# A change to a kernel

A Trainium2 kernel in raw Bass. Each change is traced through the code before it is run; then its result is given, and at the end why.

## The inputs

From the reference program:

~~~python
D_MODEL = 1024
BATCH = 1
SEQ = 256
DEPTH = 1
HEAD_DIM = 64
BRANCH_WIDTH = D_MODEL // 2
N_BRANCHES = 4
N_HEADS = BRANCH_WIDTH // HEAD_DIM
SSM_HEADS = N_HEADS
SSM_GROUPS = 2
SSM_STATE = 128
SSM_CONV = 4
SSM_CHUNK = 256
SSM_BC = SSM_GROUPS * SSM_STATE
SSM_CONV_DIM = BRANCH_WIDTH + 2 * SSM_BC
MOBA_BLOCK = 256
MOBA_TOPK = 3
MOBA_Q_CHUNK = 64
FOX_Q_BLOCK = 128
SWA_WINDOW = 128
SWA_KV_HEADS = 2
REL_BUCKETS = 32
REL_MAX_EXACT = REL_BUCKETS // 2
REL_MAX_DISTANCE = 1024
N_BIAS_HEADS = 2 * N_HEADS
D_FF = 256 * math.ceil(8 * D_MODEL / 3 / 256)
NORM_EPS = 1e-6
SPLIT_SIZES = (
    BRANCH_WIDTH,
    SSM_CONV_DIM,
    SSM_HEADS,
    3 * BRANCH_WIDTH,
    3 * BRANCH_WIDTH,
    N_HEADS,
    BRANCH_WIDTH,
    2 * SWA_KV_HEADS * HEAD_DIM,
    N_BRANCHES * D_MODEL,
)
D_IN_PROJ = sum(SPLIT_SIZES)
SPLIT_POINTS = [int(v) for v in np.cumsum(SPLIT_SIZES)[:-1]]
CHUNK = 64
Q_BLOCK = 128
N_MIX_HEADS = D_MODEL // HEAD_DIM
RWKV_DECAY_LORA = 64
def setup_inputs(seed=0):
    out = dict(first_inputs(seed))
    for name, value in second_inputs(seed + 1).items():
        if name != "x":
            out[name + "_2"] = value
    return out
def setup_inputs(seed=0):
    import zlib
    import numpy as np
    out = dict(_drawn_inputs(seed))
    spreads = {}
    factors = {'conv_b': 3.3,
     'sinks': 2.795,
     'rwkv_w2_2': 6.622,
     'rwkv_a0_2': 4.159,
     'rwkv_k_k_2': 118.866,
     'rwkv_k_a_2': 3.15,
     'rwkv_gn_g_2': 15.496,
     'rwkv_gn_b_2': 39.949,
     'mla_q_norm_g_2': 8.0,
     'mla_kv_norm_g_2': 8.0,
     'mla_q_qk_g_2': 8.0,
     'mla_k_qk_g_2': 8.0,
     'gdn_o_norm_g_2': 13.124,
     'ln_ffn_g_2': 3.564,
     'rwkv_r_k_2': 4.069}
    for name, (base, spread) in spreads.items():
        noise = np.random.default_rng([zlib.crc32(name.encode()), seed]).standard_normal(out[name].shape)
        drawn = base * np.exp(spread * noise) if base else spread * noise
        out[name] = jnp.asarray(drawn.astype(out[name].dtype))
    for name, factor in factors.items():
        out[name] = (out[name] * factor).astype(out[name].dtype)
    return out
~~~

## The kernel

This version passes the check below. Parts that the changes do not touch are left out, as marked.

~~~python
from contextlib import ExitStack
import concourse.bass as bass
from concourse import mybir
F32 = mybir.dt.float32
F32R = mybir.dt.float32r
I32 = mybir.dt.int32
ALU = mybir.AluOpType
ACT = mybir.ActivationFunctionType
AX_X = mybir.AxisListType.X
P = 128
S = 256
TT = S // P
D = 1024
KD = D // P
HD = 64
NH = 8
BW = 512
EPS = 1e-6
# ... lines 19 to 44 left out
JOBS += [("out1", i, j) for i in range(2) for j in range(2)]
JOBS += [("ffn1", i, j) for i in range(FF1_CHUNKS) for j in range(2)]
JOBS += [("in2", i, j) for i in range(7) for j in range(3 if i == 3 else 2)]
JOBS += [("out2", i, j) for i in range(2) for j in range(2)]
JOBS += [("ffn2", i, j) for i in range(FF2_CHUNKS) for j in range(2)]
JOB_AT = {j: k for k, j in enumerate(JOBS)}
SPLIT = ("in1", "branch", "out1", "ffn1", "down1", "out2", "ffn2", "down2")
PIECE = 2048
PIECES = [(n, i, j) for n, i, w in CHUNKS if n in SPLIT for j in range(-(-w // PIECE))]
PIECE_AT = {p: k for k, p in enumerate(PIECES)}
# ... lines 55 to 62 left out
def columns(table):
    at, out = 0, {}
    for name, n in table:
        out[name] = (at, at + n)
        at += n
    return out, at
# ... lines 69 to 72 left out
UNITS = [(b, h) for b in (2, 0, 1, 3) for h in range(NH)]
# ... lines 74 to 76 left out
def weight_slots(kind, index):
    k = CHUNK_AT[kind, index]
    return k % NRING, k // NRING + 1
TOKEN_CHUNKS = [("in1", 5), ("in1", 9), ("in1", 10), ("out1", 0), ("out1", 1), ("out2", 0), ("out2", 1)]
def pieces_before(kind, index, j, counted):
    return sum(1 for p in PIECES[:PIECE_AT[kind, index, j] + 1] if p[0] in counted)
def norm_fills(n):
    return [(("norm", n, b), b) for b in range(4)]
def ring(names, banks, start=0):
    return [(name, banks[(start + k) % len(banks)]) for k, name in enumerate(names)]
HIGH = [4, 5, 6, 7]
ALL8 = [4, 5, 6, 7, 0, 1, 2, 3]
FILLS = [(("table",), 4)] + norm_fills(0)
FILLS += [(("dt_T",), 5), (("xs_T", 0), 6), (("xs_T", 1), 7), (("cb", 0), 4), (("cb", 1), 5)]
FILLS += [(("y_T", i, b), 4 + 2 * (i % 2) + b) for i in range(4) for b in range(2)]
FILLS += [(("mix_T", b), 4 + b) for b in range(4)]
FILLS += norm_fills(1) + [(("down1", b), 4 + b) for b in range(4)]
FILLS += norm_fills(2)
FILLS += ring([("mla_ss",), ("lora", 0), ("lora", 1), ("lora", 2), ("lora", 3), ("rw_g", 0), ("rw_g", 1),
# ... lines 96 to 118 left out
FILLS += ring(MATS + inverse_names("rw") + SOLVE_RW + POST_RW
              + GDN_MATS + inverse_names("gd") + SOLVE_G, ALL8)
FILLS += norm_fills(3) + [(("down2", b), 4 + b) for b in range(4)]
FILL_AT = {name: k for k, (name, _) in enumerate(FILLS)}
FILL_USES = []
_seen = [0] * 8
for _name, _b in FILLS:
    FILL_USES.append(_seen[_b])
    _seen[_b] += 1
def build(nc, x, weights, params, params2, consts, tables, rel_bias, norm_final, positions, table_dram, out):
    with ExitStack() as ctx:
# ... lines 130 to 132 left out
        def sem(name):
            if name not in sems:
                sems[name] = ctx.enter_context(nc.semaphore(name))
            return sems[name]
# ... lines 137 to 140 left out
        def over(name, place, at, shape):
            return nc.alloc_sbuf_tensor_at(name, [P] + shape, F32R, offset=places[place] + 4 * at)
        rings = [sb(f"weights{i}", [P, SLOT]) for i in range(NRING)]
        X = sb("X", [P, TT, D])
        HN = placed("HN", [P, TT, D])
        HT = placed("HT", [P, KD, S])
        PRM = sb("PRM", [P, NP1])
        CST = sb("CST", [P, NC])
        NF = sb("NF", [P, D])
# ... lines 150 to 152 left out
        STAT = sb("STAT", [P, 64])
        SM8 = sb("SM8", [NH, 1792])
        negident = sb("negident", [P, P])
        one_minus_mu = sb("one_minus_mu", [P, 11])
        ARENA = placed("ARENA", [P, 26112])
# ... lines 158 to 166 stand in the diff
            n = 1
            for v in shape:
                n *= v
            a = ARENA[:, at:at + n]
            if len(shape) == 2:
                a = a.rearrange("p (a b) -> p a b", a=shape[0])
            return a
# ... lines 174 to 183 left out
        TBL = ARENA[:, 8192:8192 + NT]
# ... lines 185 to 189 left out
        GT = area(0, TT, 4 * D)
        SG = area(5632, 2, 512)
        HF1 = area(6656, 2, 512)
        XBC = area(8192, 8, S)
        CQ1, CK1 = area(10240, 4, S), area(11264, 4, S)
        BQ1, BK1 = area(12288, 4, S), area(13312, 4, S)
        DQ1, DK1 = area(14336, 4, S), area(15360, S)
        CV1, BV1, DV1 = area(15616, TT, BW), area(16640, TT, BW), area(17664, TT, P)
        YB = [HN[:, 0, :].rearrange("p (t w) -> p t w", t=TT)] + [area(17920 + 1024 * i, TT, BW) for i in range(3)]
        SILZ = HN[:, 1, :].rearrange("p (t w) -> p t w", t=TT)
        CB = area(20992, 2, 384)
# ... lines 201 to 208 stand in the diff
        LO, K3, V3, R3 = RZ[:, 0:2, :], RZ[:, 2:5, :], RZ[:, 5:8, :], RZ[:, 8:11, :]
        A3, KK, GM, BON, GG, LW, G3, E3, T3 = [area(2816 + 768 * i, 3, S) for i in range(9)]
        GZ = area(9728, 12, S)
        GQ, GK, GV, GGT = [GZ[:, 3 * i:3 * i + 3, :] for i in range(4)]
        GKB = area(12800, 3, S)
        GKE, GQD, GKD = [area(13568 + 384 * i, 3, P) for i in range(3)]
        BTk, KTk, GKT = [HN[:, 0, 384 * i:384 * (i + 1)] if i < 2 else area(14720, 384) for i in range(3)]
        VT = HN[:, 1, 0:768].rearrange("p (c w) -> p c w", c=2)
        GVT = area(15104, 2, 384)
        AT, TM, TTM, PM = [area(15872 + 1536 * i, NM, P) for i in range(4)]
        MB = area(22016, NM, P)
        MK = area(2816 + 768 * 5, NM, P)
        GAT = MB
        RR = area(23552, 2, 384)
        SA = area(24320, 2, 384)
        ST = area(25088 + 0, 3, HD)
        CQF, SQM = area(15872, 3, S), area(16640, 3, S)
        KR = area(17408, TT, ROPE)
        QM, KM = area(17472, 8, QK), area(18240, 8, QK)
        VM = area(19008, TT, MH * HD)
        SQQ = area(19520, 8, QK)
        QTm, KTm = area(20288, MH, S), area(21312, MH, S)
        COS, SIN, ROT = area(22336, TT, 16), area(22368, TT, 16), area(19520, 4, 128)
        GTMP = area(13568, 3, S)
        YM = NF[:, 0:512].rearrange("p (t w) -> p t w", t=TT)
        YT2 = HT
        HF2 = area(24576, 2, 512)
        BK = [ctx.enter_context(nc.psum_tensor(f"bank{i}", [P, 512], F32)) for i in range(8)]
        def bank_of(name):
            return BK[FILLS[FILL_AT[name]][1]]
        def job_bank(job):
            return BK[JOB_AT[job] % 4]
        def fill_arrived(eng, name):
            eng.wait_ge(sem("fills_written"), FILL_AT[name] + 1)
            return bank_of(name)
        def fill_out(ins, name):
            ins.then_inc(sem(f"fill_out{FILLS[FILL_AT[name]][1]}"), 1)
        def wait_fill_out(eng, name):
            f = FILL_AT[name]
            eng.wait_ge(sem(f"fill_out{FILLS[f][1]}"), FILL_USES[f] + 1)
        def job_arrived(eng, job):
            eng.wait_ge(sem("jobs_written"), JOB_AT[job] + 1)
            return job_bank(job)
        def job_out(ins, job):
            ins.then_inc(sem(f"job_out{JOB_AT[job] % 4}"), 1)
        def wait_job_out(eng, job):
            j = JOB_AT[job]
            eng.wait_ge(sem(f"job_out{j % 4}"), j // 4 + 1)
# ... lines 257 to 271 left out
        def wait_piece_used(eng, k):
# ... lines 273 to 281 left out
            elif PIECES[k + 1:k + 2] and PIECES[k + 1][0] == kind:
                eng.wait_ge(sem(kind + "_pieces_read"), pieces_before(kind, i, j, (kind,)))
            else:
                eng.wait_ge(sem("fills_written"), FILL_AT[kind, 3] + 1)
        def attention_units(n):
            return sum(1 for b, _ in ALL_UNITS[:n] if b != 0)
        ALL_UNITS = UNITS + [(4, h) for h in range(MH)]
        NU = len(UNITS)
        block = ctx.enter_context(nc.Block())
        @block.sync
        def _(sp):
            for k, (kind, i, width) in enumerate(CHUNKS):
                if k >= NRING:
                    was, n = CHUNKS[k - NRING][0:2]
                    if was in SPLIT:
                        sp.wait_ge(sem("pieces_split"), max(PIECE_AT[p] for p in PIECES if p[:2] == (was, n)) + 1)
# ... lines 298 to 305 left out
            sp.dma_start(out.rearrange("b (t p) d -> p (b t) d", p=P), X[:, :, :]).then_inc(sem("out_stored"), 16)
            sp.wait_ge(sem("out_stored"), 16)
        SUMSQ, MEANSQ, RMS, RSTD = [STAT[:, 2 * i:2 * i + 2] for i in range(4)]
        NEGM, RSUM, RREC, ESINK = [STAT[:, 8 + 4 * i:12 + 4 * i].rearrange("p (u t) -> p u t", u=2) for i in range(4)]
# ... lines 310 to 313 left out
        QKSS = area(22500, 16)
        POSF = area(22516, 2)
        SPX, DECAY, ACUM, FCUM, SPT = [SM8[:, a:b] for a, b in ((0, 512), (512, 768), (768, 1024), (1024, 1280), (1280, 1792))]
        BETA, GCUM, EGCUM, EKEND, GAX, GSPT, GLOG = [SM8[0:RH, a:b] for a, b in (
# ... lines 318 to 324 stand in the diff
                b = FILLS[f][1]
                if FILL_USES[f]:
                    pe.wait_ge(sem(f"fill_out{b}"), FILL_USES[f])
                return BK[b]
            def close_fill(ins):
                state["fill"] += 1
                ins.then_inc(sem("fills_written"), 1)
            def open_job(job):
                j = state["job"]
                assert JOBS[j] == job, (JOBS[j], job)
                if j >= 4:
                    pe.wait_ge(sem(f"job_out{j % 4}"), j // 4)
                return BK[j % 4]
            def close_job(ins):
                state["job"] += 1
                ins.then_inc(sem("jobs_written"), 1)
            def chunk(kind, i, k, n):
                slot, turn = weight_slots(kind, i)
                pe.wait_ge(sem(f"weights_in{slot}"), 16 * turn)
# ... lines 344 to 349 stand in the diff
                for k in ks:
                    ins = pe.matmul(o, HT[:, k, tt * P:(tt + 1) * P], w[:, k, a:a + n],
# ... lines 352 to 368 stand in the diff
                return piece_parts(k)
# ... lines 370 to 375 stand in the diff
                return ins
            def f_jobs_split(kind, i, high=OVER_HT, low=OVER_HN):
                for j in range(2):
                    w = split_piece(kind, i, j)
                    o = open_job((kind, i, j))
                    for t in range(2):
                        ins = product3(o[:, t * S:(t + 1) * S],
                                       [[part[:, k, t * P:(t + 1) * P] for k in range(KD)] for part in w],
                                       [[part[:, k, :] for k in range(KD)] for part in (high, low)])
                    close_job(ins)
            def two_f_jobs(kind, i, tiles=4):
                w = chunk(kind, i, KD, tiles * P)
# ... lines 388 to 393 left out
            def t_jobs_split(kind, i, high, low):
                for j in range(2):
                    w = split_piece(kind, i, j)
                    for tt in range(TT):
                        o = open_job((kind, i, tt)) if j == 0 else job_bank((kind, i, tt))
                        state["job"] += (1 if j == 0 and tt == 0 else 0)
                        ins = product3(o[:, j * S:(j + 1) * S],
                                       [[part[:, k, tt * P:(tt + 1) * P] for k in range(KD)] for part in (high, low)],
                                       [[part[:, k, :] for k in range(KD)] for part in w])
                        if j:
                            ins.then_inc(sem("jobs_written"), 1)
                        elif tt:
                            ins.then_inc(sem("first_halves"), 1)
                state["job"] += 1
            pe.wait_ge(sem("consts_in"), 16 * 4)
            o = open_fill(("table",))
            close_fill(pe.matmul(o[0:2 * NH, 0:384], RELB[:, :], tbl("onehot")[0:32, :], start=True, stop=True))
# ... lines 411 to 488 left out
            def values(u):
# ... lines 490 to 494 left out
                if u >= 1:
                    pe.wait_ge(sem("heads_done"), u)
# ... lines 497 to 526 left out
            def branch_T(i):
                if i == 0:
                    pe.wait_ge(sem("ya_ready"), 2)
                    pe.wait_ge(sem("heads_done"), NU)
                for b in range(2):
                    o = open_fill(("y_T", i, b))
                    for j in range(2):
                        for tt in range(TT):
                            k = 2 * b + j
                            ins = pe.transpose(o[:, j * S + tt * P:j * S + (tt + 1) * P],
                                               YB[i][:, tt, k * P:(k + 1) * P], ident)
                    close_fill(ins)
            def branch_product(i):
                wait_fill_out(pe, ("y_T", i, 0))
                wait_fill_out(pe, ("y_T", i, 1))
                for dc in range(2):
                    w = split_piece("branch", i, dc)
                    for tt in range(TT):
                        o = open_job(("branch", i, 2 * dc + tt))
                        close_job(product3(o[:, :], [[part[:, k, tt * P:(tt + 1) * P] for k in range(4)]
                                                     for part in (YT_HIGH[i % 2], YT_LOW[i % 2])],
# ... lines 548 to 553 left out
            def down(kind, high, low, nk, ready, fills):
                o = [bank_of((fills, b)) for b in range(4)]
                for b in range(4):
                    f = FILL_AT[fills, b]
                    pe.wait_ge(sem(f"fill_out{FILLS[f][1]}"), FILL_USES[f])
                for c in range(nk // 2):
                    w = split_piece(kind, c // 2, c % 2)
                    for k in range(2):
                        t = 2 * c + k
                        ready(t)
                        for tt in range(TT):
                            for dc in range(2):
                                ins = product3(o[2 * tt + dc][:, :],
                                               [[part[:, t, tt * P:(tt + 1) * P]] for part in (high, low)],
                                               [[part[:, k, dc * 512:(dc + 1) * 512]] for part in w],
                                               first=(t == 0), last=(t == nk - 1))
                                if t == nk - 1:
# ... lines 571 to 577 stand in the diff
                    for tt in range(TT):
                        k = 2 * b + j
# ... lines 580 to 587 stand in the diff
            for i in range(FF1_CHUNKS):
                f_jobs_split("ffn1", i)
            down("down1", HID1_HIGH, HID1_LOW, FF1_KT, lambda t: pe.wait_ge(sem("hidden_split"), t // 2 + 1), "down1")
            norm_transposes(2)
            w = chunk("in2", 0, KD, 416)
# ... lines 593 to 602 left out
            def tile_slots(names):
                for name, tiles in zip(names, ((0, 1), (2,))):
                    o = open_fill(name)
                    for n, t in enumerate(tiles):
                        yield o[:, n * S:(n + 1) * S], t, t == tiles[-1]
            def head_sums(names, src, ready, count):
                pe.wait_ge(sem(ready), count)
                for o, t, last in tile_slots(names):
                    ins = pe.matmul(o, prm2("blockones", 0, P), src[:, t, :], start=True, stop=True)
                    if last:
                        close_fill(ins)
            wait_job_out(pe, ("in2", 0, 0))
            wait_job_out(pe, ("in2", 0, 1))
            o = open_fill(("mla_ss",))
            for t in range(2):
                pe.matmul(o[:, 0:S], ones[:, 0:P], SQM[:, t, :], start=(t == 0), stop=(t == 1))
            close_fill(pe.matmul(o[:, S:2 * S], ones[:, 0:P], SQM[:, 2, :], start=True, stop=True))
            two_f_jobs("in2", 2)
            pe.wait_ge(sem("lora_by_act"), 1)
            for n, (pb, tiles) in enumerate(((0, (0, 1)), (0, (2,)), (HD, (0, 1)), (HD, (2,)))):
                o = open_fill(("lora", n))
# ... lines 624 to 678 left out
            pe.wait_ge(sem("heads_done"), NU + MH)
# ... lines 680 to 842 left out
            for o, m, c, h, last in pairs(lambda g: ("decay", g)):
# ... lines 844 to 846 left out
                if last:
                    close_fill(ins)
            for kind, t_src in (("gkk", GKB), ("gqk", GQ)):
                for o, m, c, h, last in pairs(lambda g: (kind, g), 3):
# ... lines 851 to 853 left out
                    if last:
                        close_fill(ins)
# ... lines 856 to 860 left out
            o = open_fill(("gst",))
# ... lines 862 to 866 left out
            close_fill(ins)
            wait_fill_out(pe, ("gst",))
            for par in range(2):
                o = open_fill(("gr1", par))
# ... lines 871 to 874 left out
                close_fill(ins)
# ... lines 876 to 880 left out
                wait_fill_out(pe, ("gqk", g))
            outputs([("o", 0), ("o", 1)], [(SA, GAT)], lambda t: GQD[:, t, :], ST)
            head_sums([("o_ss", 0), ("o_ss", 1)], GQ, "gdn_squares", 3)
            wait_fill_out(pe, ("yM_T",))
            pe.wait_ge(sem("y2_split"), 1)
            for b in range(4):
                pe.wait_ge(sem(f"fill_out{b}"), FILL_USES[FILL_AT["norm", 3, b]])
            for dc in range(2):
                t_jobs_split("out2", dc, OVER_HN, OVER_HT)
            norm_transposes(3)
            for i in range(FF2_CHUNKS):
                f_jobs_split("ffn2", i)
            down("down2", HID2_HIGH, HID2_LOW, FF2_KT,
# ... lines 894 to 903 left out
        STAGED = {job: n for n, job in enumerate(
# ... lines 905 to 908 left out
        def _(act):
            act.dma_start(X[:, :, :], x.rearrange("b (t p) d -> p (b t) d", p=P)).then_inc(sem("x_in"), 16)
# ... lines 911 to 914 left out
            act.dma_start(NF[:, :], norm_final).then_inc(sem("late_in"), 16)
            act.dma_start(POS[:, :], positions).then_inc(sem("late_in"), 16)
            def root(n, src, dst, ready, done):
# ... lines 918 to 937 stand in the diff
                kind, i, _ = PIECES[k]
                slot, turn = weight_slots(kind, i)
                act.wait_ge(sem(f"weights_in{slot}"), 16 * turn)
                if k >= 2:
                    wait_piece_used(act, k - 2)
                act.activation(piece_parts(k)[0], piece_source(k), ACT.Copy).then_inc(sem("pieces_high"), 1)
            def norm_gains(n):
                gain = [prm("norm_mix", 0, 8), prm("norm_ffn", 0, 8), prm("ln_mix", 0, 8), prm("ln_ffn", 0, 8)][n]
                for b in range(4) if n != 2 else (0, 2):
                    o = fill_arrived(act, ("norm", n, b))
                    if n != 2:
                        for j in range(2):
                            k = 2 * b + j
                            ins = act.activation((OVER_HT if n else FIRST_HIGH)[:, k, :], o[:, j * S:(j + 1) * S], ACT.Copy,
                                                 scale=gain[:, k:k + 1])
                        ins.then_inc(sem("operand_high"), 1)
                        continue
                    for j in range(2):
                        k = 2 * b + j
                        ins = act.activation(HT[:, k, :], o[:, j * S:(j + 1) * S], ACT.Copy, scale=gain[:, k:k + 1])
                    fill_out(ins, ("norm", n, b))
            def stage(job, reader):
                o = job_arrived(act, job)
# ... lines 961 to 963 left out
                stage_readers.append(reader)
                act.activation(STG[:, n % 2, :], o[:, :], ACT.Copy)
                return o
            stage_readers = []
            def conv_tap(n, release=True):
                job, half, _ = conv_tile(n)
                w, bias = conv_weights(n)
                if n < 8 and half == 0:
                    split_high(2 * job[1] + job[2] + 2)
# ... lines 973 to 981 left out
                if half and release:
                    act.wait_ge(sem("conv_tap"), n + 1)
                    act.sem_inc(sem(f"job_out{JOB_AT[job] % 4}"), 1)
# ... lines 985 to 999 left out
            def flat(t):
                return t.rearrange("p a b -> p (a b)")
# ... lines 1002 to 1020 left out
            for i, dst, scale in ((4, flat(CK1[:, 0:2, :]), 1.0), (5, CV1[:, 0, :], 1.0),
# ... lines 1022 to 1024 left out
                split_high(2 * i + 2)
                take(("in1", i, 0), dst, scale)
            split_high(21)
            for tt in range(TT):
                o = job_arrived(act, ("in1", 10, tt))
                act.activation(SILZ[:, tt, :], o[:, :], ACT.Tanh, scale=0.5).then_inc(sem("z_tanh"), 1)
            def exps(u):
                br, h = ALL_UNITS[u]
                act.wait_ge(sem("scores_read"), u + 1)
                if u >= 2:
# ... lines 1035 to 1038 left out
                    act.wait_ge(sem("heads_done"), u - 1)
# ... lines 1040 to 1045 left out
                for tt, (c0, c1) in enumerate(((0, P), (P, 384))):
                    ins = act.activation(p[:, c0:c1], s[:, c0:c1], ACT.Exp, bias=NEGM[:, u % 2, tt:tt + 1],
                                         scale=-1.0, accum_out=RSUM[:, u % 2, tt:tt + 1])
                ins.then_inc(sem("probs_ready"), 1)
            def take_probs_T(u):
# ... lines 1051 to 1055 left out
                act.activation(PT_[:, u % 2, :], BK[6][:, 0:384], ACT.Copy).then_inc(sem("probsT_by_act"), 1)
            act.wait_ge(sem("table_stored"), 16)
            for u in range(NU + 1):
                if u < NU:
# ... lines 1060 to 1079 stand in the diff
                    if i >= 2:
                        job_arrived(act, ("branch", i - 2, 3))
                    for j in range(2):
                        ins = act.activation(YT_HIGH[i % 2][:, 2 * b + j, :], o[:, j * S:(j + 1) * S], ACT.Copy,
# ... lines 1084 to 1089 stand in the diff
                split_high(PIECE_AT["branch", i, 0] + 3)
                if i < 2:
                    take_y_T(i + 2)
            for b in range(4):
                o = fill_arrived(act, ("mix_T", b))
                act.activation(flat(OVER_HT[:, 2 * b:2 * b + 2, :]), o[:, :], ACT.Copy)\
                    .then_inc(sem("operand_high"), 1)
            out1 = PIECE_AT["out1", 0, 0]
            for k in range(out1 + 2, out1 + 5):
                split_high(k)
            norm_stats(1)
            split_high(out1 + 5)
            norm_gains(1)
            for c in range(FF1_CHUNKS):
                k = PIECE_AT["ffn1", c, 0]
                split_high(k + 2)
# ... lines 1106 to 1108 left out
                act.activation(SG[:, c % 2, :], o[:, :], ACT.Tanh, scale=0.5).then_inc(sem("ffn_tanh"), 1)
                split_high(k + 3)
                act.wait_ge(sem("hidden_ready"), c + 1)
                act.activation(flat(HID1_HIGH[:, 2 * c:2 * c + 2, :]), HF1[:, c % 2, :], ACT.Copy)\
                    .then_inc(sem("hidden_high"), 1)
            for k in range(PIECE_AT["down1", 0, 0] + 2, PIECE_AT["out2", 0, 0]):
                split_high(k)
# ... lines 1116 to 1119 left out
            act.activation(flat(CQF[:, 0:2, :]), o[:, :], ACT.Copy)
            job_out(act.activation(flat(SQM[:, 0:2, :]), o[:, :], ACT.Square), ("in2", 0, 0))
            o = job_arrived(act, ("in2", 0, 1))
            act.activation(CQF[:, 2, :], o[:, 0:S], ACT.Copy)
            act.activation(SQM[:, 2, :], o[:, 0:S], ACT.Square)
# ... lines 1125 to 1146 left out
            act.activation(LO[:, 1, :], LO[:, 1, :], ACT.Tanh, scale=0.5).then_inc(sem("lora_by_act"), 1)
# ... lines 1148 to 1166 left out
            act.activation(BETA, BETA, ACT.Tanh, scale=0.5).then_inc(sem("beta_tanh"), 1)
# ... lines 1168 to 1177 left out
            act.activation(E3[:, :, :], GM[:, :, :], ACT.Exp, scale=-1.0).then_inc(sem("decay_exp"), 1)
# ... lines 1179 to 1185 left out
            act.activation(GGT[:, 0, :], o[:, S:2 * S], ACT.Tanh, scale=0.5).then_inc(sem("gg_tanh"), 1)
            o = job_arrived(act, ("in2", 6, 1))
            act.activation(flat(GGT[:, 1:3, :]), o[:, :], ACT.Tanh, scale=0.5).then_inc(sem("gg_tanh"), 1)
# ... lines 1189 to 1221 left out
            out2 = PIECE_AT["out2", 0, 0]
# ... lines 1223 to 1225 left out
            act.activation(OVER_HN[:, 0:5, :], YT2[:, 0:5, :], ACT.Copy).then_inc(sem("y2_high"), 1)
# ... lines 1227 to 1232 left out
            act.activation(OVER_HN[:, 5:8, :], YT2[:, 5:8, :], ACT.Copy).then_inc(sem("y2_high"), 1)
            for k in range(out2 + 2, out2 + 5):
                split_high(k)
            norm_stats(4)
            split_high(out2 + 5)
            norm_gains(3)
            def hidden2_high(q):
                act.wait_ge(sem("hidden_ready"), FF1_CHUNKS + q + 1)
                act.activation(flat(HID2_HIGH[:, 2 * q:2 * q + 2, :]), HF2[:, q % 2, :], ACT.Copy)\
                    .then_inc(sem("hidden_high"), 1)
            for q in range(2 * FF2_CHUNKS):
                c, j = divmod(q, 2)
                split_high(PIECE_AT["ffn2", c, j] + 2)
# ... lines 1246 to 1248 left out
                job_out(act.activation(HF2[:, q % 2, :], o[:, :], ACT.Relu), ("ffn2", c, j))
# ... lines 1250 to 1252 left out
            for k in range(PIECE_AT["down2", 0, 0] + 2, len(PIECES)):
                split_high(k)
        @block.vector
        def _(dve):
            steps = [0]
            def link(ins):
                steps[0] += 1
                ins.then_inc(sem("dve_steps"), 1)
                dve.wait_ge(sem("dve_steps"), steps[0])
            def bc(ap, shape):
                return ap.to_broadcast(shape)
            def flat(t):
                return t.rearrange("p a b -> p (a b)")
            def norm_scale(m):
# ... lines 1267 to 1280 stand in the diff
                dve.wait_ge(sem("operand_high"), operand_parts[0])
            def split_low(k):
                if k >= len(PIECES):
                    return
                dve.wait_ge(sem("pieces_high"), k + 1)
                high, low = piece_parts(k)
                dve.tensor_tensor(low, piece_source(k), high.bitcast(F32), ALU.subtract)\
                    .then_inc(sem("pieces_split"), 1)
            def norm_gains(n):
                gain = [prm("norm_mix", 0, 8), prm("norm_ffn", 0, 8), prm("ln_mix", 0, 8), prm("ln_ffn", 0, 8)][n]
                if n != 2:
                    fill_arrived(dve, ("norm", n, 3))
                for b in range(4) if n != 2 else (1, 3):
                    o = fill_arrived(dve, ("norm", n, b))
                    if n != 2:
# ... lines 1296 to 1302 left out
                        fill_out(ins, ("norm", n, b))
# ... lines 1304 to 1307 left out
                    fill_out(ins, ("norm", n, b))
            def take(job, dst, scale=1.0):
                o = job_arrived(dve, job)
                job_out(dve.tensor_scalar(dst, o[:, :], scale, None, ALU.mult), job)
# ... lines 1312 to 1318 left out
            def conv_taps(n):
                job, half, _ = conv_tile(n)
                w, _ = conv_weights(n)
# ... lines 1322 to 1388 left out
            for i, dst, scale in ((4, flat(CK1[:, 2:4, :]), 1.0), (5, CV1[:, 1, :], 1.0),
                                  (6, flat(DQ1[:, 2:4, :]), 0.125), (7, flat(BQ1[:, 2:4, :]), 0.125),
                                  (8, flat(BK1[:, 2:4, :]), 1.0), (9, BV1[:, 1, :], 1.0)):
                split_low(2 * i + 2)
                split_low(2 * i + 3)
                take(("in1", i, 1), dst, scale)
            for tt in range(TT):
                dve.wait_ge(sem("z_tanh"), tt + 1)
                o = job_bank(("in1", 10, tt))
                job_out(dve.scalar_tensor_tensor(out=SILZ[:, tt, :], in0=SILZ[:, tt, :], scalar=1.0, in1=o[:, :],
# ... lines 1399 to 1414 left out
            def finish_head(u):
# ... lines 1416 to 1418 left out
                y = (YM if br == 4 else YB[br])[:, :, h * HD:(h + 1) * HD]
                if br == 0:
                    dve.tensor_tensor(y, o, y, ALU.add).then_inc(sem("heads_done"), 1)
                    return
                if br == 3:
                    link(dve.tensor_tensor(RSUM[:, u % 2, :], RSUM[:, u % 2, :], ESINK[:, u % 2, :], ALU.add))
# ... lines 1425 to 1430 stand in the diff
                if u < NU:
# ... lines 1432 to 1449 stand in the diff
                    dve.wait_ge(sem("y_high"), 2 * i + b + 1)
                    for j in range(2):
                        k = 2 * b + j
                        ins = dve.scalar_tensor_tensor(out=YT_LOW[i % 2][:, k, :], in0=o[:, j * S:(j + 1) * S],
# ... lines 1454 to 1456 left out
                    fill_out(ins, ("y_T", i, b))
            take_y_T(0)
            split_low(PIECE_AT["branch", 0, 1])
            take_y_T(1)
            for i in range(4):
                for j in range(4):
                    dc, tt = divmod(j, 2)
                    job = ("branch", i, j)
                    if tt:
                        split_low(PIECE_AT["branch", i, dc] + 2)
# ... lines 1467 to 1481 stand in the diff
            for b in range(4):
                operand_high_arrived()
                fill_out(dve.tensor_tensor(flat(OVER_HN[:, 2 * b:2 * b + 2, :]), bank_of(("mix_T", b))[:, :],
                                           flat(OVER_HT[:, 2 * b:2 * b + 2, :]).bitcast(F32), ALU.subtract), ("mix_T", b))
            def add_to_x(o, tt, dc, scale):
                xs = X[:, tt, dc * 512:(dc + 1) * 512]
                return dve.scalar_tensor_tensor(out=xs, in0=o[:, :], scalar=scale, in1=xs, op0=ALU.mult, op1=ALU.add)
            def add_out(kind, scale):
                for dc in range(2):
                    split_low(PIECE_AT[kind, dc, 0] + 2)
                    if dc == 0:
                        split_low(PIECE_AT[kind, dc, 1] + 2)
                    for tt in range(TT):
                        o = job_arrived(dve, (kind, dc, tt))
                        job_out(add_to_x(o, tt, dc, scale), (kind, dc, tt))
            def add_down(kind, scale):
                for b in range(4):
                    o = fill_arrived(dve, (kind, b))
                    fill_out(add_to_x(o, b // 2, b % 2, scale), (kind, b))
            add_out("out1", 0.5)
            norm_scale(1)
            split_low(PIECE_AT["ffn1", 0, 1])
# ... lines 1504 to 1510 left out
            for c in range(FF1_CHUNKS):
                split_low(PIECE_AT["ffn1", c, 0] + 2)
                dve.wait_ge(sem("ffn_tanh"), c + 1)
                sg = SG[:, c % 2, :]
                job_out(dve.scalar_tensor_tensor(out=sg, in0=sg, scalar=1.0, in1=job_bank(("ffn1", c, 0))[:, :],
# ... lines 1516 to 1522 left out
                dve.sem_inc(sem(f"job_out{JOB_AT['ffn1', c, 1] % 4}"), 1)
# ... lines 1524 to 1616 left out
            dve.tensor_scalar(QKSS, QKSS, 1.0 / QK, EPS, ALU.mult, ALU.add).then_inc(sem("qk_means"), 1)
# ... lines 1618 to 1850 left out
            split_low(PIECE_AT["ffn2", 0, 1])
# ... lines 1852 to 1854 left out
            for q in range(2 * FF2_CHUNKS):
                c, j = divmod(q, 2)
                split_low(PIECE_AT["ffn2", c, j] + 2)
# ... lines 1858 to 1863 left out
            for k in range(PIECE_AT["down2", 0, 0] + 2, len(PIECES)):
                split_low(k)
            add_down("down2", 1.0)
        @block.gpsimd
        def _(pool):
# ... lines 1869 to 1871 left out
            for b in range(4):
                wait_fill_out(pool, ("norm", 0, b))
# ... lines 1874 to 1881 left out
            wait_fill_out(pool, ("cb", 1))
            for u, (br, h) in enumerate(UNITS):
                if br == 0:
                    pool.wait_ge(sem("probs_ready"), u + 1)
# ... lines 1886 to 1891 stand in the diff
                                 KR[:, tt, :].unsqueeze(1).to_broadcast([P, MH, ROPE]))\
                    .then_inc(sem("key_rope_by_pool"), 1)
            pool.wait_ge(sem("heads_done"), NU + MH)
            pool.wait_ge(sem("decay_exp"), 1)
# ... lines 1896 to 1898 left out
def kernel(**inputs):
# ... lines 1900 to 1909 left out
    dq = splits["dq"].reshape(D, 2, 4, HD).transpose(0, 2, 1, 3).reshape(D, 512)
    bq, bk, bv = np.split(splits["b"], 3, axis=1)
    cq, ck, cv = np.split(splits["c"], 3, axis=1)
    pad = np.zeros((D, 88), w.dtype)
# ... lines 1914 to 1921 left out
    per_chunk = {
        "in1": lambda i: k_tiles(in1[i]),
        "gate": lambda i: k_tiles(splits["gate"][:, i * 512:(i + 1) * 512]),
        "branch": lambda i: k_tiles(a["w_branch"][0, i]),
        "out1": lambda i: k_tiles(a["w_out"][0][:, i * 512:(i + 1) * 512]),
        "ffn1": lambda i: k_tiles(np.concatenate([fg[:, i * 256:(i + 1) * 256], fu[:, i * 256:(i + 1) * 256]], axis=1)),
        "down1": lambda i: k_tiles(a["w_ffn_down"][0][i * 512:(i + 1) * 512]),
        "in2": lambda i: k_tiles(in2[i]),
        "out2": lambda i: k_tiles(a["w_out_2"][0][:, i * 512:(i + 1) * 512]),
# ... lines 1931 to 1938 left out
    def rows(v, at=0):
# ... lines 1940 to 1979 left out
    after = np.where(key >= t, 0.0, NEG)
# ... lines 1981 to 1991 left out
    for name in arrays:
        arrays[name] = np.ascontiguousarray(arrays[name])
        args.append(nc.dram_tensor(name, arrays[name].shape, mybir.dt.from_np(arrays[name].dtype),
                                   kind="ExternalInput").ap())
    args.append(nc.dram_tensor("bias_rows_dram", (2 * NH, P, 384), F32, kind="Internal").ap())
    args.append(nc.dram_tensor("out_dram", (1, S, D), F32, kind="ExternalOutput").ap())
# ... lines 1998 to 2000 left out
~~~

## The check

Each version is built for the chip and then run in the instruction-level simulator with its race detector on. The run must end, and the outputs must be finite and agree with the reference within bounds. A version can fail by a data race, a semaphore race, a deadlock, NaN or inf, wrong values, a read of memory that it has not written, or a refusal by the build. The simulator fills memory that was never written with NaN and refuses most reads of bytes that still belong to an earlier tile.

## Change 1, to the kernel above

~~~diff
--- before.py
+++ after.py
@@ -158,9 +158,9 @@
         OVER_HT, OVER_HN = over("OVER_HT", "HT", 0, [KD, S]), over("OVER_HN", "HN", 0, [KD, S])
         FIRST_HIGH, FIRST_LOW = over("FIRST_HIGH", "BIAS", 0, [KD, S]), over("FIRST_LOW", "BIAS", KD * S, [KD, S])
         W_HIGH = [[over(f"W_HIGH{b}{i}", "ARENA", at, [PIECE]) for i, at in enumerate(ats)]
-                  for b, ats in enumerate(((10240, 12288), (0, 2048)))]
+                  for b, ats in enumerate(((10240, 14336), (0, 2048)))]
         W_LOW = [[over(f"W_LOW{b}{i}", "ARENA", at, [PIECE]) for i, at in enumerate(ats)]
-                 for b, ats in enumerate(((14336, 24064), (4096, 6144)))]
+                 for b, ats in enumerate(((12288, 24064), (4096, 6144)))]
         HID1_HIGH, HID1_LOW = over("HID1_HIGH", "ARENA", 0, [FF1_KT, S]), over("HID1_LOW", "ARENA", 16384, [FF1_KT, S])
         HID2_HIGH, HID2_LOW = over("HID2_HIGH", "ARENA", 8192, [FF2_KT, S]), over("HID2_LOW", "ARENA", 16384, [FF2_KT, S])
         def area(at, *shape):
@@ -201,8 +201,9 @@
         XDT = area(21760, TT, BW)
         SB_, PB_, PT_ = area(22784, 2, 384), area(23552, 2, 384), area(24320, 2, 384)
         YT_HIGH = [over(f"YT_HIGH{i}", "ARENA", at, [4, S]) for i, at in enumerate((8192, 9216))]
-        YT_LOW = [over(f"YT_LOW{i}", "ARENA", at, [4, S]) for i, at in enumerate((16384, 21504))]
-        TMP = area(20992, 512)
+        YT_LOW = [over(f"YT_LOW{i}", "ARENA", at, [4, S]) for i, at in enumerate((16384, 22016))]
+        TMP = area(20992, 2, 512)
+        SQ1 = area(8192, 2, 512)
         STG = area(22784, 2, 512)
         ACC, TH = area(25088, 2, S), area(25600, 2, S)
         RZ = area(0, 11, S)
@@ -318,7 +319,13 @@
             (0, 256), (256, 512), (512, 768), (768, 896), (1024, 1280), (1280, 1536), (1536, 1792))]
         @block.tensor
         def _(pe):
-            state = {"fill": 0, "job": 0}
+            state = {"fill": 0, "job": 0, "operand": None}
+            def wait_operand(k):
+                if state["operand"] is not None:
+                    if k % 2 == 0:
+                        wait_fill_out(pe, (*state["operand"], k // 2))
+                    if k == KD - 1:
+                        state["operand"] = None
             def open_fill(name):
                 f = state["fill"]
                 assert FILLS[f][0] == name, (FILLS[f], name)
@@ -344,6 +351,7 @@
                 return rings[slot][:, 0:k * n].rearrange("p (k n) -> p k n", k=k)
             def product_f(o, w, a, n=P):
                 for k in range(KD):
+                    wait_operand(k)
                     ins = pe.matmul(o, w[:, k, a:a + n], HT[:, k, :], start=(k == 0), stop=(k == KD - 1))
                 return ins
             def product_t(o, w, tt, a, n, ks=range(KD)):
@@ -352,17 +360,20 @@
                                     start=(k == 0), stop=(k == KD - 1))
                 return ins
             def norm_transposes(n):
-                pe.wait_ge(sem("hn_ready"), 2 * (n + 1))
+                banks = []
                 for b in range(4):
-                    o = open_fill(("norm", n, b))
-                    for j in range(2):
-                        for tt in range(TT):
+                    banks.append(open_fill(("norm", n, b)))
+                    state["fill"] += 1
+                for tt in range(TT):
+                    pe.wait_ge(sem(f"hn{tt}_ready"), n + 1)
+                    for b in range(4):
+                        for j in range(2):
                             k = 2 * b + j
-                            ins = pe.transpose(o[:, j * S + tt * P:j * S + (tt + 1) * P],
+                            ins = pe.transpose(banks[b][:, j * S + tt * P:j * S + (tt + 1) * P],
                                                HN[:, tt, k * P:(k + 1) * P], ident)
-                    close_fill(ins)
-                for b in range(4):
-                    wait_fill_out(pe, ("norm", n, b))
+                        if tt == TT - 1:
+                            ins.then_inc(sem("fills_written"), 1)
+                state["operand"] = ("norm", n)
             def split_piece(kind, i, j):
                 k = PIECE_AT[kind, i, j]
                 pe.wait_ge(sem("pieces_split"), k + 1)
@@ -370,6 +381,7 @@
             def product3(o, left, right, first=True, last=True):
                 n = len(left[0])
                 for k in range(n):
+                    wait_operand(k)
                     for a, b in ((0, 0), (0, 1), (1, 0)):
                         ins = pe.matmul(o, left[a][k], right[b][k], start=(first and k == 0 and a + b == 0),
                                         stop=(last and k == n - 1 and a == 1))
@@ -571,7 +583,7 @@
                                     close_fill(ins)
                     if t < nk - 1:
                         ins.then_inc(sem(kind + "_pieces_read"), 1)
-            pe.wait_ge(sem("mixed_ready"), 1)
+            pe.wait_ge(sem("mixed_by_pool"), 12)
             for b in range(4):
                 o = open_fill(("mix_T", b))
                 for j in range(2):
@@ -580,8 +592,7 @@
                         ins = pe.transpose(o[:, j * S + tt * P:j * S + (tt + 1) * P],
                                            HN[:, tt, k * P:(k + 1) * P], ident)
                 close_fill(ins)
-            for b in range(4):
-                wait_fill_out(pe, ("mix_T", b))
+            state["operand"] = ("mix_T",)
             for dc in range(2):
                 t_jobs_split("out1", dc, OVER_HT, OVER_HN)
             norm_transposes(1)
@@ -918,20 +929,23 @@
                 act.wait_ge(sem(ready), n)
                 act.activation(dst, src, ACT.Sqrt).then_inc(sem(done), 1)
             def norm_stats(m):
-                if m == 0:
-                    act.wait_ge(sem("x_in"), 16)
-                elif m in (1, 4):
-                    for j in range(4):
-                        wait_job_out(act, ("out1" if m == 1 else "out2", j // 2, j % 2))
-                elif m == 2:
-                    for b in range(4):
-                        wait_fill_out(act, ("down1", b))
-                else:
-                    act.wait_ge(sem("x2_ready"), 2)
                 for tt in range(TT):
+                    if m == 0:
+                        act.wait_ge(sem("x_in"), 16)
+                    elif m in (1, 4):
+                        for dc in range(2):
+                            wait_job_out(act, ("out1" if m == 1 else "out2", dc, tt))
+                    elif m == 2:
+                        for dc in range(2):
+                            wait_fill_out(act, ("down1", 2 * tt + dc))
+                    else:
+                        act.wait_ge(sem("x2_ready"), tt + 1)
                     act.activation(HN[:, tt, :], X[:, tt, :], ACT.Square, accum_out=SUMSQ[:, tt:tt + 1])\
                         .then_inc(sem("sums_ready"), 1)
                 root(m + 1, MEANSQ, RMS, "means_ready", "roots_ready")
+                if m != 2:
+                    act.wait_ge(sem("rstd_ready"), m + 1)
+                    act.activation(HN[:, 1, :], X[:, 1, :], ACT.Copy, scale=RSTD[:, 1:2]).then_inc(sem("hn1_ready"), 1)
             def split_high(k):
                 if k >= len(PIECES):
                     return
@@ -1060,20 +1074,23 @@
                     exps(u)
                 if u >= 1:
                     take_probs_T(u - 1)
+                if u == 18:
+                    act.wait_ge(sem("ya_gated"), 1)
+                    for tt in range(TT):
+                        act.activation(SQ1[:, tt, :], YB[0][:, tt, :], ACT.Square,
+                                       accum_out=SUMSQ[:, tt:tt + 1]).then_inc(sem("ya_sums"), 1)
+                if u == 20:
+                    root(1, MEANSQ, RMS, "ya_means", "ya_roots")
+                if u == 26:
+                    act.wait_ge(sem("heads_done"), 24)
+                    split_high(PIECE_AT["branch", 0, 0])
                 if u < NU and u % 2:
                     i, tt = divmod(u // 2, 2)
                     o = job_arrived(act, ("gate", i, tt))
                     job_out(act.activation(GT[:, tt, i * 512:(i + 1) * 512], o[:, :], ACT.Tanh, scale=0.5),
                             ("gate", i, tt))
             act.dma_start(P2[:, 0:NP2], params2).then_inc(sem("params2_in"), 16)
-            for tt in range(TT):
-                act.wait_ge(sem("ya_gated"), 1)
-                if tt == 0:
-                    split_high(PIECE_AT["branch", 0, 0])
-                    split_high(PIECE_AT["branch", 0, 1])
-                act.activation(STG[:, tt, :], YB[0][:, tt, :], ACT.Square,
-                               accum_out=SUMSQ[:, tt:tt + 1]).then_inc(sem("ya_sums"), 1)
-            root(1, MEANSQ, RMS, "ya_means", "ya_roots")
+            act.wait_ge(sem("heads_done"), NU)
             def take_y_T(i):
                 for b in range(2):
                     o = fill_arrived(act, ("y_T", i, b))
@@ -1084,6 +1101,7 @@
                                              scale=prm("ssm_norm", 2 * b + j) if i == 0 else 1.0)
                     ins.then_inc(sem("y_high"), 1)
             take_y_T(0)
+            split_high(PIECE_AT["branch", 0, 1])
             take_y_T(1)
             for i in range(4):
                 split_high(PIECE_AT["branch", i, 0] + 2)
@@ -1267,14 +1285,15 @@
                 dve.wait_ge(sem("sums_ready"), 2 * (m + 1))
                 dve.tensor_scalar(MEANSQ, SUMSQ, 1.0 / D, EPS, ALU.mult, ALU.add).then_inc(sem("means_ready"), 1)
                 dve.wait_ge(sem("roots_ready"), m + 1)
-                link(dve.reciprocal(RSTD, RMS))
+                dve.reciprocal(RSTD, RMS).then_inc(sem("rstd_ready"), 1)
+                dve.wait_ge(sem("rstd_ready"), m + 1)
                 for tt in range(TT):
                     if m == 2:
                         dve.scalar_tensor_tensor(out=X[:, tt, :], in0=X[:, tt, :], scalar=RSTD[:, tt:tt + 1],
                                                  in1=NF[:, :], op0=ALU.mult, op1=ALU.mult).then_inc(sem("x2_ready"), 1)
-                    else:
-                        dve.tensor_scalar(HN[:, tt, :], X[:, tt, :], RSTD[:, tt:tt + 1], None, ALU.mult)\
-                            .then_inc(sem("hn_ready"), 1)
+                    elif tt == 0:
+                        dve.tensor_scalar(HN[:, 0, :], X[:, 0, :], RSTD[:, 0:1], None, ALU.mult)\
+                            .then_inc(sem("hn0_ready"), 1)
             operand_parts = [0]
             def operand_high_arrived():
                 operand_parts[0] += 1
@@ -1425,6 +1444,20 @@
                 link(dve.reciprocal(RREC[:, u % 2, :], RSUM[:, u % 2, :]))
                 dve.tensor_tensor(y, o, bc(RREC[:, u % 2, :].unsqueeze(2), [P, TT, HD]), ALU.mult)\
                     .then_inc(sem("heads_done"), 1)
+            def normalise_ssd(u):
+                if u == 17:
+                    dve.wait_ge(sem("heads_done"), 16)
+                    dve.scalar_tensor_tensor(out=flat(YB[0]), in0=flat(YB[0]), scalar=0.5, in1=flat(SILZ), op0=ALU.mult,
+                                             op1=ALU.mult).then_inc(sem("ya_gated"), 1)
+                elif u == 19:
+                    dve.wait_ge(sem("ya_sums"), 2)
+                    dve.tensor_scalar(MEANSQ, SUMSQ, 1.0 / BW, EPS, ALU.mult, ALU.add).then_inc(sem("ya_means"), 1)
+                elif u == 21:
+                    dve.wait_ge(sem("ya_roots"), 1)
+                    link(dve.reciprocal(RSTD, RMS))
+                    for tt in range(TT):
+                        dve.tensor_scalar(YB[0][:, tt, :], YB[0][:, tt, :], RSTD[:, tt:tt + 1], None, ALU.mult)\
+                            .then_inc(sem("ya_ready"), 1)
             for u in range(NU + 1):
                 if u == 16:
                     dve.wait_ge(sem("bias_in"), 16)
@@ -1432,18 +1465,10 @@
                     bias_scores(u)
                 if u >= 1:
                     finish_head(u - 1)
-            dve.tensor_scalar(SPT[:, 0:1], SPT[:, 0:1], 1.0, None, ALU.mult)
-            dve.wait_ge(sem("heads_done"), NU)
-            dve.scalar_tensor_tensor(out=flat(YB[0]), in0=flat(YB[0]), scalar=0.5, in1=flat(SILZ), op0=ALU.mult,
-                                     op1=ALU.mult).then_inc(sem("ya_gated"), 1)
-            split_low(PIECE_AT["branch", 0, 0])
-            dve.wait_ge(sem("ya_sums"), 2)
-            dve.tensor_scalar(MEANSQ, SUMSQ, 1.0 / BW, EPS, ALU.mult, ALU.add).then_inc(sem("ya_means"), 1)
-            dve.wait_ge(sem("ya_roots"), 1)
-            link(dve.reciprocal(RSTD, RMS))
-            for tt in range(TT):
-                dve.tensor_scalar(YB[0][:, tt, :], YB[0][:, tt, :], RSTD[:, tt:tt + 1], None, ALU.mult)\
-                    .then_inc(sem("ya_ready"), 1)
+                if u >= 17:
+                    normalise_ssd(u)
+                if u == 27:
+                    split_low(PIECE_AT["branch", 0, 0])
             def take_y_T(i):
                 for b in range(2):
                     o = fill_arrived(dve, ("y_T", i, b))
@@ -1467,15 +1492,11 @@
                     o = job_arrived(dve, job)
                     g = GT[:, tt, i * D + dc * 512:i * D + (dc + 1) * 512]
                     mix = HN[:, tt, dc * 512:(dc + 1) * 512]
-                    job_out(dve.scalar_tensor_tensor(out=TMP if i else mix, in0=g, scalar=1.0, in1=o[:, :],
-                                                     op0=ALU.add, op1=ALU.mult), job)
-                    if i:
-                        wait_job_out(dve, job)
-                        ins = dve.tensor_tensor(mix, mix, TMP, ALU.add)
-                        if (i, j) == (3, 3):
-                            ins.then_inc(sem("mixed_ready"), 1)
-                        else:
-                            link(ins)
+                    n = 4 * i + j - 4
+                    if n >= 2:
+                        dve.wait_ge(sem("mixed_by_pool"), n - 1)
+                    job_out(dve.scalar_tensor_tensor(out=TMP[:, n % 2, :] if i else mix, in0=g, scalar=1.0,
+                                                     in1=o[:, :], op0=ALU.add, op1=ALU.mult), job)
                 if i < 2:
                     take_y_T(i + 2)
             fill_arrived(dve, ("mix_T", 3))
@@ -1886,6 +1907,15 @@
                     pool.wait_ge(sem("heads_written"), u - 1)
                     pool.tensor_tensor(PT_[:, u % 2, :], PB_[:, u % 2, :], CB[:, h // 4, :], ALU.mult)\
                         .then_inc(sem("mix_by_pool"), 1)
+            for i in range(1, 4):
+                for j in range(4):
+                    dc, tt = divmod(j, 2)
+                    n = 4 * i + j - 4
+                    wait_job_out(pool, ("branch", i, j))
+                    mix = HN[:, tt, dc * 512:(dc + 1) * 512]
+                    if i > 1:
+                        pool.wait_ge(sem("mixed_by_pool"), n - 3)
+                    pool.tensor_tensor(mix, mix, TMP[:, n % 2, :], ALU.add).then_inc(sem("mixed_by_pool"), 1)
             wait_job_out(pool, ("in2", 0, 1))
             for tt in range(TT):
                 pool.tensor_copy(KM[:, tt * MH:(tt + 1) * MH, NOPE:QK],
~~~

### Trace

**1. The diff, hunk by hunk.**
- `W_HIGH` set 0 becomes (10240, 14336) and `W_LOW` set 0 becomes (12288, 24064).
- `YT_LOW[1]` moves to 22016. `TMP` becomes two halves at 20992..22016. `SQ1` is new at 8192..9216.
- PE gains `state["operand"]` and `wait_operand`, called in `product_f` and `product3`.
- `norm_transposes` opens four banks, then runs tt outermost on `hn0_ready` and `hn1_ready`.
- `mix_T` waits `mixed_by_pool` 12. Its block of fill waits becomes a lazy operand.
- ACT `norm_stats` waits per tt and writes `HN[:, 1, :]` itself on `rstd_ready`.
- ACT and DVE move the ssm normalisation to u = 17..21 and piece (branch,0,0) to u = 26/27.
- DVE drops the mix add. Pool does 12 adds with `mixed_by_pool`.

**2. Arena moves.** Do the new weight places land on live data at u = 26? `UNITS` runs branch 2, 0, 1, 3, eight heads each. `split_high` writes 10240..12288 (CQ1, CK1) after `heads_done` 24, when branches 2, 0 and 1 are finished. `split_low` writes 12288..14336 (BQ1, BK1) after `finish_head(26)`. Piece (branch,0,1) writes 14336..16384 (DQ1, DK1, part of CV1) and 24064..26112 (which includes part of PT_). ACT issues it after `act.wait_ge(sem("heads_done"), NU)`. Which set `piece_parts` picks is not printed, but 8192 words at 0 hold GT there, so set 0 is the only one that fits.

**3. Can ACT block at u = 26?** It waits for the weights of branch chunk 0, whose load waits on an older chunk. `NRING` and PE's place for the gate jobs are left out. By that line ACT has issued `exps(26)` and `take_probs_T(25)`, so PE can reach scores(27). The printed lines show no cycle.

**4. SSM normalisation.** u=17: DVE waits `heads_done` 16, which covers head 15 of branch 0, and raises `ya_gated`. u=18: ACT squares YB[0] into SQ1 and raises `ya_sums` to 2. u=19: DVE raises `ya_means`. u=20: ACT takes the root. u=21: DVE scales YB[0]. ACT(18) needs DVE(17) and DVE(21) needs ACT(20), so the chain goes forward. SQ1 lies over XBC. The ssm heads are finished by then, and `YT_HIGH[0]` is written later by ACT, which by then has waited `ya_means`, raised by DVE after its wait for `ya_sums` 2.

**5. Mix adds.** n = 4i+j-4 runs 0..11. For n=0 and 1, TMP halves 0 and 1 are written without a wait. n=2 waits `mixed_by_pool` 1, which is add 0, the last reader of half 0. n=11 waits 10, which is add 9 on half 1. Pool waits `job_out` of (branch,i,j), raised by DVE's TMP write. The i=0 writes of `mix` come earlier on that engine and are covered. For i=2, n=4 waits 1, the previous add to the same slice. n=11 waits 8, which is add 7. PE waits 12. All operands are SBUF, legal for GpSimd. `TMP` at 20992..22016 ends where `YT_LOW[1]` begins, so those two do not meet.

**6. norm_scale and norm_stats counters.** `rstd_ready` rises once for each m in 0..4, and each wait is m+1. `hn0_ready` and `hn1_ready` skip m=2, so n = 0..3 waits 1..4 for m = 0, 1, 3, 4. ACT's Copy over `HN[:, 1, :]` follows its own Square through `sums_ready`, `means_ready`, `roots_ready` and `rstd_ready`. DVE's write of `HN[:, 0, :]` follows `sums_ready`. These orders hold.

**7. Operand waits.** After `norm_transposes(1)` the first product is `product3` with eight k, waiting fill_out of banks 0..3 at k = 0, 2, 4, 6, then clearing the state. For `mix_T` the first out1 product does the same. In the in2 phase the first consumer stands in left-out lines. `product_t` has no such wait, and whether it comes first is not shown.

**8. The removed joint wait in norm_stats.** Before, m = 1 waited for all four out1 jobs ahead of any write to HN. Now tt=0 waits only

`wait_job_out(act, ("out1" if m == 1 else "out2", dc, tt))`

for (out1,0,0) and (out1,1,0), then runs `act.activation(HN[:, tt, :], X[:, tt, :], ACT.Square, ...)` on HN words 0..1023. X[:, 0, :] is complete by then. Is HN itself free? `OVER_HN = over("OVER_HN", "HN", 0, [KD, S])` covers the same bytes: words 0..1023 are k = 0..3, all 256 tokens.

**9. Who reads OVER_HN last?** `t_jobs_split("out1", dc, OVER_HT, OVER_HN)` passes it as `low`. For dc=1 PE issues j=0 tt=0, j=0 tt=1, j=1 tt=0, j=1 tt=1. The third product raises `jobs_written` for (out1,1,0). The fourth still reads `part[:, k, 128:256]` of OVER_HN for k = 0..7, in the `(1, 0)` matmuls of `product3`. Meanwhile DVE takes (out1,1,0) in `add_to_x` and raises its `job_out`, and ACT passes both tt=0 waits. The jobs use separate banks and separate `job_out` semaphores, so neither wait stands for (out1,1,1).

**10. Does another ACT wait cover it?** Ahead of `norm_stats(1)` come `split_high(out1+2..out1+4)`. out1+4 calls `wait_piece_used` on out1+2, piece (out1,1,0), which both token tiles read in the j=0 pass. That body is partly left out, but `first_halves` exists for the end of exactly that pass. Piece (out1,1,1), the one in use during the fourth product, is waited for only by `split_high(out1 + 5)`, after `norm_stats(1)`. Nothing printed orders the Square after that product. The overlap is real in time as well: the fourth product is 24 matmuls of 256 columns, while DVE's step is one 512-column PSUM add.

**11. The other uses.** m = 4 repeats it with out2: OVER_HN is `high` there, and the same tt=1, j=1 product still reads words 0..1023. m=2 waits `down1` fills per tt; those products read the HID1 parts, not HN. m=3 waits `x2_ready` tt+1, and nothing pending reads HN.

**12. Weighing.** The pool handoff, the ssm chain and the arena moves close. The lazy in2 operand and the u=26 weight wait rest on unseen lines. The ACT Square into HN[:, 0, :] against PE's reads of OVER_HN in (out1,1,1) is unordered on every schedule, and comes before the in2 phase. The forecast is a data race between ACT and PE in SBUF. The race detector should report the pair first.

Verdict before the run: it fails with a data race (chance of passing: 7 in 100).

### Result

The version failed with a data race.

~~~text
RaceCondition: Single-core race (core 0)
WRITE(HN) without proper synchronization with prior op READ(OVER_HN_50) which is PE instruction #1906, but this WRITE is only synchronized with PE instructions through #1903.
Prior Instruction I-2433 :  PE Matmult out=[dt.float32@bank1_set+256:[[512, 128], [1, 256]]] in=[dt.float32r@W_HIGH01_54_set:[[2048, 128], [1, 256]], dt.float32r@OVER_HN_50_set+128:[[2048, 128], [1, 128]]] start_tensor_calc=False stop_tensor_calc=False tile_size=(128, 128) tile_position=(0, 0) 
Current Instruction I-7342 : ACT Activation wait:S[job_out0]>=15 out=[dt.float32@HN_set:[[2048, 128], [1, 1024]], dt.float32@STAT_set:[[64, 128], [1, 1]]] in=[dt.float32@X_set:[[2048, 128], [1, 1024]], 0, 1, 0] func=ActivationFunctionType.Square  update:S[sums_ready]++1
~~~

## Trying a fix

Step 9 found this: PE #1906 is a `(1, 0)` matmul of the fourth product, reading OVER_HN+128 into bank1+256, job (out1,1,1). ACT's Square waits only job_out0 >= 15, covering PE through #1903. The repair adds a wait for that job's `jobs_written`, at m = 4 too.

~~~diff
--- before.py
+++ after.py
@@ -934,4 +934,6 @@
                         act.wait_ge(sem("x_in"), 16)
                     elif m in (1, 4):
+                        if tt == 0:
+                            job_arrived(act, ("out1" if m == 1 else "out2", 1, 1))
                         for dc in range(2):
                             wait_job_out(act, ("out1" if m == 1 else "out2", dc, tt))
~~~

`jobs_written` reaches the count of (kind,1,1) only after PE's last product over OVER_HN, so both Squares follow every read. The pieces that product needs are split before `norm_stats`, so no cycle arises, and the per-tile `job_out` waits still guard X. The wait takes nothing from the semaphore. What remains is a later fault hidden by this one, mainly the lazy operand waits in the partly printed in2 phase. Chance of passing: 88 in 100.

The patched version stopped with an error in the simulator.

~~~text
RuntimeError: Attempt to read from psum tensor bank2 but that data is in the middle of an accumulation group. 
~~~

### A second try, on top of the first

The run shows the first fault gone and another, hidden by it, exposed. The message names only bank2. `norm_fills` puts fill b in bank b, which jobs also use. `job_out0` >= 15 in the earlier message makes (out1,1,0) job 56, so (ffn1,0,0) is job 58, in bank2. The change replaced the four fill waits with the lazy operand. `open_job` waits only `job_out2`, and `product3` at k = 0 only norm fill 0, so PE opens a group in bank2 while ACT or DVE still reads norm fill 2, which PE awaits only at k = 4. A job must also wait for the norm fill in its own bank. By the `JOBS` lines, with likely 11 ffn1 chunks, (ffn2,0,0) is job 99 in bank3 and repeats the slip. `open_job` serves both and keeps the lazy waits.

~~~diff
--- before.py
+++ after.py
@@ -342,4 +342,8 @@
                 if j >= 4:
                     pe.wait_ge(sem(f"job_out{j % 4}"), j // 4)
+                if state["operand"] is not None:
+                    name = (*state["operand"], j % 4)
+                    if FILLS[FILL_AT[name]][1] == j % 4:
+                        wait_fill_out(pe, name)
                 return BK[j % 4]
             def close_job(ins):
~~~

The job opened behind a norm now starts only after the fill in its bank is read; the first full product waits for the other fills. The mix_T fills lie in banks 4 to 7 and add no wait. The old code waited for all four norm fills before the first job, so this smaller wait should form no cycle. The counts are those of `wait_fill_out`. The main risk is an in2 reader in left-out lines that skips `wait_operand`. Chance of passing: 87 in 100.

The patched version passed the check.

The runs confirm both waits in the simulator; no chip ran the patched version. Neither fault is merely silenced. The second message does not name the reader of bank2: that it was the reader of norm fill 2 follows from the job number and the printed waits, and the passing run bears it out. The first tile's Square no longer overlaps the last out product, while the second tile keeps its own `job_out` waits. The first ffn1 job now waits for norm fill 2 before k = 0, so part of the lazy start is given up. The m = 4 wait and the ffn2 case, whose job number rests on a likely chunk count, were not tested alone.

## Why change 1 failed

The passing kernel's m = 1 branch waited for all four out jobs before touching HN, and the per-tile wait dropped that. A wait per token tile is enough for X, but HN is also the scratch output of the Square, and its first tile lies over four k tiles of the operand for all tokens. Engines run in parallel and are ordered only by semaphores, so on a chip a late read could feed squares to the product.

The second fault has its own rule: a job or fill may open its first group in a PSUM bank × quadrant only after every reader of the job or fill that last used it is done. Norm fills and jobs share banks 0 to 3 but count in separate semaphores, `fill_out` and `job_out`, and `open_job` looks at the latter alone. Before the change, the four `wait_fill_out` calls at the end of `norm_transposes` joined the two.

The trace in hindsight. Steps 8 to 10 decided the verdict, and the first message confirms them. Two details are false, and neither bears on the verdict. Step 2 says that 24064..26112 includes part of `PT_`. It includes all of `PT_` (24320..25088) and the last 256 words of `PB_` (23552..24320). Step 4 calls unit 15 "head 15 of branch 0", but it is head 7, the last of that branch's eight. Step 7 saw the lazy waits at k = 0, 2, 4, 6 but did not ask which bank the first job writes, so it missed the second fault, which the first one hid until it was mended. Steps 2, 3, 7 and 10 rested partly on left-out lines. The patched version passed with the arena moves, pool handoff and u = 26 wait unchanged, which settles those doubts for the simulator only. The m = 4 race of step 11 never showed in a run; the patched version waits there as well.

To carry over. When a joint wait is split per tile, check that the scratch output of the newly early instruction does not overlay an operand that the other tile's product still reads. When waits for fills become lazy, compare each fill's PSUM bank with the bank that the first product opens.
